# A change to a kernel

A Trainium2 kernel in raw Bass. Each change is traced through the code before it is run; then its result is given, and at the end why.

## The inputs

From the reference program:

~~~python
D_MODEL = 1024
BATCH = 1
SEQ = 512
DEPTH = 1
N_META = 16
BLOCK_Q = 128
EPS = 1e-6
NEG_INF = -1e30
SSM_WIDTH = D_MODEL // 2
SSM_GROUP = 16
SSM_GROUPS = SSM_WIDTH // SSM_GROUP
SSM_STATE = 64
DT_MIN = 1e-3
DT_MAX = 1e-1
ATT_HEADS = 4
QK_DIM = 64
V_DIM = 2 * QK_DIM
ATT_WIDTH = ATT_HEADS * V_DIM
QK_COLS = ATT_HEADS * 2 * QK_DIM
IN_COLS = SSM_WIDTH + 2 * QK_COLS + ATT_WIDTH + 2 * D_MODEL
SPLITS = (SSM_WIDTH,
          SSM_WIDTH + QK_COLS,
          SSM_WIDTH + 2 * QK_COLS,
          SSM_WIDTH + 2 * QK_COLS + ATT_WIDTH,
          SSM_WIDTH + 2 * QK_COLS + ATT_WIDTH + D_MODEL)
D_FF = ((8 * D_MODEL // 3 + 127) // 128) * 128
CONV_W = 3
DEPTH_2 = 2
GLA_HEADS = 4
GLA_DK = D_MODEL // 2 // GLA_HEADS
GLA_DV = D_MODEL // GLA_HEADS
GLA_GATE_RANK = 16
GLA_TAU = 16.0
GLA_CHUNK = 64
NSA_HEADS = 16
NSA_GROUPS = 4
NSA_HPG = NSA_HEADS // NSA_GROUPS
NSA_HEAD_DIM = D_MODEL // NSA_HEADS
CMP_BLOCK = 32
CMP_STRIDE = 16
CMP_HIDDEN = 256
SLC_BLOCK = 64
def setup_inputs(seed=0):
    out = dict(first_inputs(seed))
    for name, value in second_inputs(seed + 1).items():
        if name != "x":
            out[name + "_2"] = value
    return out
def setup_inputs(seed=0):
    import zlib
    import numpy as np
    out = dict(_drawn_inputs(seed))
    spreads = {}
    factors = {'ssm_a_re': 200.0,
     'ssm_glu_b': 8.0,
     'conv_b': 3.193,
     'gla_norm_g_2': 3.464,
     'nsa_cmp_pe_2': 3.792,
     'ssm_a_im': 10.739,
     'ssm_log_dt': 2.73,
     'ssm_b_re': 11.721,
     'ssm_b_im': 19.061,
     'ssm_c_re': 11.363,
     'ssm_c_im': 14.065}
    for name, (base, spread) in spreads.items():
        noise = np.random.default_rng([zlib.crc32(name.encode()), seed]).standard_normal(out[name].shape)
        drawn = base * np.exp(spread * noise) if base else spread * noise
        out[name] = __import__('jax').numpy.asarray(drawn.astype(out[name].dtype))
    for name, factor in factors.items():
        out[name] = (out[name] * factor).astype(out[name].dtype)
    return out
~~~

## The kernel

This version passes the check below. Parts that the changes do not touch are left out, as marked.

~~~python
from contextlib import ExitStack, contextmanager
import itertools
import math
import numpy as np
import concourse.bass as bass
from concourse import mybir
F32 = mybir.dt.float32
I32 = mybir.dt.int32
U32 = mybir.dt.uint32
F32R = mybir.dt.float32r
BF16 = mybir.dt.bfloat16
ALU = mybir.AluOpType
ACT = mybir.ActivationFunctionType
AX = mybir.AxisListType
P = 128
D = 1024
KD = D // P
SEQ = 512
META = 16
T1 = SEQ + META
HALF = T1 // 2
TT = SEQ // P
# ... lines 23 to 32 left out
GH = 4
NH = 16
NG = 4
NCMP = 31
NE = 16
# ... lines 38 to 40 left out
NB = SEQ // P + NGRP - 1
# ... lines 42 to 46 left out
NX = SEQ // P - 1
SPLITS = 5
def constants():
# ... lines 50 to 66 left out
    pos = np.arange(SEQ).reshape(TT, P)
# ... lines 68 to 71 left out
    s["restart"] = np.broadcast_to((np.arange(SEQ) % 64 != 0).astype(np.float32), (P, SEQ))
# ... lines 73 to 83 left out
    s["cos"], s["sin"] = rope(np.arange(SEQ))
# ... lines 85 to 94 left out
    thr = [[[128.0 * k if g2 < g else 1e9 for k in range(1, SEQ // P)] for g2 in range(NGRP)] for g in range(NGRP)]
# ... lines 96 to 121 left out
        self.place, self.before, self.last, self.n_ring = [], [], [None] * RING, 0
# ... lines 123 to 191 left out
class Router:
    def __init__(self, K, tag, layer, xT, bank):
        self.K, self.nc, self.ps, self.xT, self.bank, self.base = K, K.nc, K.ps, xT, bank, K.n_normed
# ... lines 195 to 204 left out
        self.hi_done, self.lo_done = K.sems(tag, "hi_done", "lo_done")
        self.loaded, self.padded, self.turned, self.evac, self.evac_v, self.part_done, self.part_out, self.lg_done, self.rh_done, self.rl_done = K.sems(
            tag, "loaded", "padded", "turned", "evac", "evac_v", "part_done", "part_out", "lg_done", "rh_done", "rl_done")
    def keep_warm(self, n, bank, c0=0):
# ... lines 209 to 231 left out
    def load(self, pool):
        self.nc.gpsimd.memset(self.wr[:, :, NE:32], 0.0).then_inc(self.padded, 1)
        pool.dma_start(self.wr[:, :, 0:NE], self.K.A["moe_w_router_2"].rearrange("(k p) e -> p k e", p=P)).then_inc(self.loaded, 16)
        pool.dma_start(self.pick[:], self.K.const(2, "pick")).then_inc(self.loaded, 16)
# ... lines 236 to 246 left out
    def partial(self, pe, u):
        if u == 0:
            pe.wait_ge(self.loaded, 32)
# ... lines 250 to 283 left out
    def scalar_end(self, act, junk, centred):
# ... lines 285 to 291 left out
        self.K.square_root(act, 0, junk, centred)
        self.K.square_root(act, 1, junk, centred)
        self.round_x(act, 0)
        self.K.square_root(act, 2, junk, centred)
# ... lines 296 to 298 left out
        self.K.square_root(act, 3, junk, centred)
# ... lines 300 to 314 left out
def dense(x):
    return x[:].rearrange("p k c -> p (k c)")[:, 0:KD * SEQ].rearrange("p (k c) -> p k c", k=KD)
# ... lines 317 to 328 left out
class Program:
    def __init__(self, nc, A, places1, places2, root):
        self.nc, self.A, self.p1, self.p2, self.root, self.stage_sems = nc, A, places1, places2, root, []
        self.offset = {}
        self.ps = root.enter_context(nc.psum_tensor("ps", [P, 8, 512], F32))
# ... lines 334 to 342 left out
        self.W = Weights(self.ring, self.sems("slab_landed", *range(RING + EXTRA)), self.sem("slab_used"))
# ... lines 344 to 363 left out
    def sems(self, tag, *names):
        return [self.sem(f"{tag}_{x}") for x in names]
# ... lines 366 to 411 left out
        A = self.A
# ... lines 413 to 461 left out
    def norm_stage(self, tag, gam, bet, dstT=None, dstT_lo=None, to_dram=None):
        nc, ps, W, h, st = self.nc, self.ps, self.W, self.h, self.lst
        with self.new_stage() as ctx:
            normed, turned, evac, lo_out, own = self.sems(tag, "normed", "turned", "evac", "lo_out", "own")
# ... lines 466 to 507 left out
    def residual(self, link, t, new, centred, scale=ALPHA):
        st, y = self.lst, self.h[:, t, :].rearrange("p (a c) -> p a c", a=2)
        link(self.nc.vector.scalar_tensor_tensor(y, y, scale, new, ALU.mult, ALU.add, accum_out=st[:, 3, t:t + 1]))
        self.nc.vector.tensor_scalar(st[:, 4, t:t + 1], st[:, 3, t:t + 1], -1 / D, None, ALU.mult).then_inc(centred, 1)
    def squares(self, act, junk, centred):
        for t in range(TT):
            act.wait_ge(centred, t + 1)
# ... lines 515 to 526 left out
    def square_root(self, act, t, junk, centred):
        lst = self.lst
        act.wait_ge(centred, t + 1)
# ... lines 530 to 535 left out
    def norm_tile(self, dve, link, t, tmp, gam, bet, centred):
        x, lst = self.h[:, t, :], self.lst
        dve.wait_ge(centred, t + 1)
# ... lines 539 to 569 left out
    def front_stage(self, m):
        nc, ps, W, A, h = self.nc, self.ps, self.W, self.A, self.h
        with self.new_stage() as ctx:
# ... lines 573 to 605 left out
            x_in, u_in, t_in, y_stored = (self.sems("fr_" + n, *range(c)) for n, c in (("x_in", 6), ("u_in", 4), ("t_in", 4), ("y_stored", 4)))
            (a_in, c_in, b_in, g_in, m_in, lam_in, zeroed, start, a_turned, sin_in, sin_out, padded, c_turned, c_out, rs, normed, turned, evac, low,
             lam_sum, lam_exp, proj_out, v_read, vt_built, vt_done, vt_out, r_built, k_done, k_out, x_done, x_out, x_read,
             s_out, y_done, y_out, sq_done, r_done, q_out, u_stored, k_stored, own, actown) = self.sems(
                "fr", "a_in", "c_in", "b_in", "g_in", "m_in", "lam_in", "zeroed", "start", "a_turned", "sin_in", "sin_out", "padded", "c_turned",
# ... lines 611 to 620 left out
            a_loads = [(an[:, 0], A["ssm_a_re"].rearrange("o (j g) p -> (o j) (g p)", g=2)),
                       (an[:, 1], A["ssm_a_im"].rearrange("o (j g) p -> (o j) (g p)", g=2)),
                       (ldt, A["ssm_log_dt"][0].partition_broadcast(P))]
# ... lines 624 to 629 left out
            lam_loads = [(lam4[:, i, :], A[n][0].partition_broadcast(P)) for i, n in enumerate(("lam_q1", "lam_k1", "lam_q2", "lam_k2"))]
# ... lines 631 to 773 left out
            def _(act):
                for to, frm in a_loads:
                    act.dma_start(to, frm).then_inc(a_in, 16)
                act.preload_act_table_set("natural_log_exp_and_others")
                act.wait_ge(zeroed, 4)
# ... lines 779 to 798 left out
                for what, i in moves:
# ... lines 800 to 846 left out
                    elif what == "k":
                        act.wait_ge(k_done, i + 1)
                        if i == 0:
                            act.wait_ge(zeroed, 4)
# ... lines 851 to 863 left out
            def _(pool):
                nc.gpsimd.memset(eps, EPS).then_inc(zeroed, 1)
                nc.gpsimd.memset(st[:, 0, :], 0.0).then_inc(zeroed, 1)
                nc.gpsimd.memset(Kp[:], 0.0).then_inc(zeroed, 1)
                nc.gpsimd.memset(bpad[:], 0.0).then_inc(zeroed, 1)
                for t in range(TT):
                    pool.wait_ge(x_in[1 + t], 16)
                for to, frm in b_loads:
                    pool.dma_start(to, frm).then_inc(b_in, 16)
                for to, frm in lam_loads:
                    pool.dma_start(to, frm).then_inc(lam_in, 16)
                for to, frm in m_loads:
                    pool.dma_start(to, frm).then_inc(m_in, 16)
# ... lines 877 to 918 left out
            def _(dve):
# ... lines 920 to 1023 left out
                dve.wait_ge(zeroed, 4)
# ... lines 1025 to 1135 left out
            def _(sp):
                for n, (to, frm) in enumerate(x_loads):
                    sp.dma_start(to, frm).then_inc(x_in[n], 16)
                for to, frm in c_loads:
                    sp.dma_start(to, frm).then_inc(c_in, 16)
                sp.dma_start(g1, A["norm1_g"][0].partition_broadcast(P)).then_inc(g_in, 16)
                W.send(sp)
    def attend_stage(self, m):
        nc, ps, W = self.nc, self.ps, self.W
# ... lines 1145 to 1153 left out
        with self.new_stage() as ctx:
# ... lines 1155 to 1160 left out
            m_done, s_done, s_read, maxed, exped, w_done, t_done, t_out, o_done, o_out, own = self.sems(
# ... lines 1162 to 1166 left out
            def _(pe):
                def attention(it):
# ... lines 1169 to 1187 left out
                    if 0 <= u < N:
# ... lines 1189 to 1193 left out
                        for b in range(i + 1):
                            n, c0 = KT[b]
                            to = ps[0:n, 2, 0:nq] if b == 0 else ps[:, 3, P * (b - 1):P * (b - 1) + nq]
                            ins = nc.tensor.transpose(to, w[0:nq, u % 2, c0:c0 + n], self.ident[0:nq, 0:nq])
# ... lines 1198 to 1304 left out
            def _(pool):
# ... lines 1306 to 1309 left out
                for to, frm in m["mx_loads"]:
                    pool.dma_start(to, frm).then_inc(m["mx_loaded"], 16)
# ... lines 1312 to 1317 left out
    def mix_stage(self, m):
        nc, ps, W, A, h = self.nc, self.ps, self.W, self.A, self.h
        with self.new_stage() as ctx:
# ... lines 1321 to 1326 left out
            mean128, gb, sub, loads, loaded = m["mean128"], m["gb"], m["sub"], m["mx_loads"], m["mx_loaded"]
            eps = sb(ctx, "mx_eps", [P, 1])
            sq = h[:].rearrange("p t d -> p (t d)")[:, 0:H1 * T1].rearrange("p (a c) -> p a c", a=H1)
            (start, sq_done, r_done, at_done, at_hi, at_lo, y_hi, y_lo, ys_done, ys_hi, ys_lo, mx_hi, m_out, u_out,
             dve_out, gated, x_in, own, actown) = self.sems(
# ... lines 1332 to 1339 left out
            xs0, xs1 = self.over("fd_xs0", [P, 2, SEQ], "n2_g"), self.over("fd_xs1", [P, 2, 2, SEQ], "uT", (FFN_LINE - self.offset["uT"]) % LINE)
            xh0 = self.over("fd_xh0", [P, 2, SEQ], "mx_yl", 2 * T1 * 4 + (FFN_LINE - self.offset["mx_yl"] - 2 * T1 * 4) % LINE)
# ... lines 1342 to 1344 left out
            def glu(i, n=1):
                y, i = (gT, i) if i < 16 else (g_more, i - 16)
                return y[:, i:i + n, 0:SEQ]
            (loaded2, h_added, rs, normed, turned, xt_hi, xt_lo, o_read, a_done, a_out, b_done, c_done, ge_done, g_done, f_hi, f_lo,
             xs_hi, xs_lo, dn_read, y_done, y_added, x_turned, x_hi, x_lo, o_done) = self.sems(
                "ff", "loaded", "h_added", "rs", "normed", "turned", "xt_hi", "xt_lo", "o_read", "a_done", "a_out", "b_done", "c_done",
                "ge_done", "g_done", "f_hi", "f_lo", "xs_hi", "xs_lo", "dn_read", "y_done", "y_added", "x_turned", "x_hi", "x_lo", "o_done")
            loads2 = [(g2[:], A["norm2_g"][0].partition_broadcast(P))]
# ... lines 1353 to 1376 left out
            def _(pe):
# ... lines 1378 to 1384 left out
                pe.wait_ge(loaded, 16 * len(loads))
# ... lines 1386 to 1495 left out
            def _(act):
# ... lines 1497 to 1503 left out
                act.wait_ge(loaded, 16 * len(loads))
                for i in range(4):
# ... lines 1506 to 1508 left out
                    nc.scalar.activation(sg[:, i % 2].rearrange("p (a c) -> p a c", a=2), pair(at["u", i]), ACT.Sigmoid,
                                         bias=gb[:, i:i + 1]).then_inc(u_out, 1)
# ... lines 1511 to 1586 left out
            def _(pool):
# ... lines 1588 to 1592 left out
                for to, frm in loads2:
                    pool.dma_start(to, frm).then_inc(loaded2, 16)
            @block.vector
            def _(dve):
# ... lines 1597 to 1606 left out
                dve.wait_ge(loaded, 16 * len(loads))
# ... lines 1608 to 1673 left out
                for it in range(FT + 1):
                    if it:
                        F.lo(dve, it + 2)
                    if it < FT:
# ... lines 1678 to 1681 left out
                        link(V.tensor_scalar(c_[:, s], a[:, 2:2 + SEQ], cw[:, 0, it:it + 1], cw[:, 3, it:it + 1], ALU.mult, ALU.add))
                        link(V.scalar_tensor_tensor(c_[:, s], a[:, 3:3 + SEQ], cw[:, 1, it:it + 1], c_[:, s], ALU.mult, ALU.add))
                        V.scalar_tensor_tensor(c_[:, s], a[:, 4:4 + SEQ], cw[:, 2, it:it + 1], c_[:, s], ALU.mult, ALU.add).then_inc(c_done, 1)
# ... lines 1685 to 1707 left out
    def first_block(self, x):
        A, sb = self.A, self.sb
        with ExitStack() as at:
            flat = self.h[:].rearrange("p t d -> p (t d)")
            m = {"hT": x[0], "hlo": x[1], "uT": sb(at, "uT", [P, 4, T1]), "mlam": sb(at, "mlam", [P, 1]),
                 "v": flat[:, 0:2560].rearrange("p (b c) -> p b c", b=TT + 1),
                 "oT": flat[:, 2560:2560 + H1 * T1].rearrange("p (a c) -> p a c", a=H1), "qkT": self.sb_line(at, "qkT", [P, 8, T1], FFN_LINE)}
            ws = self.sb_line(at, "mx_ws", [P, 2, 2, 2048], FFN_LINE)
            hi_done, lo_done, m["proj_done"], m["gate_done"], m["gate_out"], m["pr_done"], m["mx_done"], m["mx_lo"], m["y_in"], m["mx_loaded"], m["alibi_in"] = self.sems(
                "mx", "hi_done", "lo_done", "proj_done", "gate_done", "gate_out", "pr_done", "mx_done", "mx_lo", "y_in", "loaded", "alibi_in")
            f = {z[0:2]: c for c, z in enumerate(FRONT)}
            turn = {z: c for c, z in enumerate(mix_turns())}
            read = [(m["proj_done"], f["p", 2 * i + 1] + 1) for i in range(6)] + [(m["proj_done"], f["t", 5 * j + 4] + 1) for j in range(2)]
            read += [(m["gate_done"], 4 * q + 4) for q in range(8)] + [(m["pr_done"], turn["u", 3] + 1)]
            read += [(m["pr_done"], turn[z, i] + 1) for z in "sa" for i in (3, 7)]
            homes, free_by = Split.in_turn(ws, 21, read)
            m["alibi"] = sb(at, "xs_alibi", [P, T1])
            m["ws"], m["read"] = ws, read
            with ExitStack() as fr:
                m["S"] = Split(self.W, self.nc, homes, self.n_in + self.n_glu + self.n_so + self.n_ao + self.n_o, [2048] * 25,
                               hi_done, lo_done, free_by)
                self.front_stage(m)
            m["gT"] = sb(at, "gT", [P, 16, T1])
            m["mean128"], m["gb"], m["sub"] = sb(at, "mean128", [P, P]), sb(at, "mx_gb", [P, 4]), sb(at, "mx_sub", [P, 1])
            m["mx_loads"] = [(m["mean128"][:], self.const(1, "mean128")),
                             (m["gb"][:], A["ssm_glu_b"].rearrange("o (t p) -> p (o t)", p=P)),
                             (m["sub"][:], A["subln_g"].rearrange("o p -> p o"))]
            m["spare"] = self.over("ws_qkT", [P, 2, 2048], "qkT")[:]
            wide = self.over("ws_gT", [P, 2, 4224], "gT")
            homes += [ws[:, 1], m["spare"]] + [wide[:, i, 0:4096].rearrange("p (y c) -> p y c", y=2) for i in (1, 0)]
            free_by += [read[19], None, (m["mx_done"], KD), (m["mx_lo"], KD)]
            self.attend_stage(m)
            self.mix_stage(m)
    def gla_project(self, m):
        nc, ps, W, A, h = self.nc, self.ps, self.W, self.A, self.h
        with self.new_stage() as ctx:
# ... lines 1744 to 1750 stand in the diff
            X, e = m["xT"][:, 0:GH], m["xT"][:, GH:2 * GH]
            junk, tmp = nc.alloc_sbuf_tensor_at("gl_junk", [P, D], F32, offset=154176)[:], h[:, TT, :]
            zeros = rT[:, 0:4]
            mn = m["o"][:, 0:GH]
            spare = h[:, TT, :]
            Sm, mask, mean, rr = spare[:, 0:128].rearrange("p (a c) -> p a c", a=2), spare[:, 128:192], spare[:, 192:320], spare[:, 320:832]
            state = kt[:, 0:2].rearrange("p a (b c) -> p (a b) c", c=256)
            gn = sb(ctx, "gl_gn", [P, 2])
            eps = sb(ctx, "gl_eps", [P, 1])
            ws = self.sb_line(ctx, "gp_ws", [P, 2, 2, 2048], 0)
            sq = kt[:, 2:4]
            loaded, start, qk_done, qk_out, low_done, low_out, z_done, z_out, e_done, cs_done, eb_done, dd_done, et_done, \
                v_read, v_done, v_out, r_done, r_out, hi_done, lo_done, e_free, own, actown, kt_done, kt_out, s_done, s_out, kv_done, st_done, \
                o_done, o_out, sq_done, sq_sum, mean_done, mean_out, rs, o_ready, oh_done, ol_done, go_read, y_done, y_out = self.sems(
                    "gp", "loaded", "start", "qk_done", "qk_out", "low_done", "low_out", "z_done", "z_out", "e_done",
# ... lines 1766 to 1774 stand in the diff
                      free_by)
            bank = (5, 6, 7, 0, 1, 2, 3, 4)
            units = [(hd, p) for hd in range(GH) for p in range(4)]
            N = len(units)
            turns = range(-2, N + 3)
# ... lines 1780 to 1786 stand in the diff
            block = ctx.enter_context(nc.Block())
            def rows(n):
                return slice(64 * (n % 2), 64 * (n % 2) + 64)
            def head_of(it):
                return (it - 6) // 4 if 6 <= it <= N + 2 and (it - 6) % 4 == 0 else None
# ... lines 1792 to 1801 stand in the diff
                        pe.wait_ge(z_out, i - 3)
                    self.fm_product3(w, (i % 2) * P, x, ps[:, bank[i], :], qk_done)
                self.tm_product3(pe, S, 5, 4, x, v_read, v_done, lambda t: pe.wait_ge(qk_out, (5, 7, 8, 8)[t]))
                def groups(it):
                    if it < 0:
                        pe.wait_ge(e_free, 1)
                        pe.wait_ge(v_out, it + 4)
                        for hd in (2 * it + 4, 2 * it + 5):
                            for t in range(TT):
                                ins = nc.tensor.transpose(ps[:, 2 + hd, P * t:P * t + P], kt[:, hd, t * P:(t + 1) * P], self.ident[:])
                            ins.then_inc(kt_done, 1)
                        yield
                    if 0 <= it < N:
                        hd, p = units[it]
                        if it == 0:
                            pe.wait_ge(kt_out, GH)
                        else:
                            pe.wait_ge(s_out, it)
                        for n in (2 * p, 2 * p + 1):
                            c = slice(64 * n, 64 * n + 64)
                            ins = nc.tensor.matmul(ps[rows(n), 2, 0:64], kn[:, hd, c], qd[:, hd, c], start=True, stop=True)
                        ins.then_inc(s_done, 1)
                        if it:
                            pe.wait_ge(st_done, 2 * it)
                        for n in (2 * p, 2 * p + 1):
                            nc.tensor.matmul(ps[:, 4 + n % 2, 0:256], ktok[rows(n), p, hd * P:(hd + 1) * P],
                                             v[rows(n), p, 256 * hd:256 * hd + 256], start=True, stop=True).then_inc(kv_done, 1)
                        yield
                    if 1 <= it <= N:
                        hd, p = units[it - 1]
                        pe.wait_ge(s_out, it)
                        pe.wait_ge(st_done, 2 * it - 1)
                        if it == 1:
                            pe.wait_ge(v_out, TT)
                        else:
# ... lines 1837 to 1856 left out
                    n_step = 0
                    for n_pass, x_pass in enumerate(passes[it]):
                        j, k = divmod(x_pass, 24)
                        if k == 0:
                            w = S.both(pe, 9 + j // 2, slab_view(KD, 256))
                            if j >= 2:
                                pe.wait_ge(r_out, j - 1)
                            else:
                                pe.wait_ge(v_out, 1)
                        a, b = THREE[k % 3]
                        k //= 3
                        ins = nc.tensor.matmul(ps[:, j % 2, :], w[a][:, k, (j % 2) * P:(j % 2) * P + P], x[b][:, k].bitcast(F32R),
                                               start=(k == 0 and a == b), stop=(k == KD - 1 and a == 1))
                        if k == KD - 1 and a == 1:
                            ins.then_inc(r_done, 1)
                        if n_step * len(passes[it]) <= total * n_pass and n_step < total:
                            next(todo)
                            n_step += 1
                    for _ in todo:
                        pass
                def bank_free(t):
                    if t == 0:
                        pe.wait_ge(r_out, 8)
                    elif t == 1:
                        pe.wait_ge(st_done, 2 * N)
                    elif t == 2:
                        pe.wait_ge(o_out, N)
                    else:
                        pe.wait_ge(s_out, N)
                        pe.wait_ge(mean_out, GH)
                self.out_product3(pe, S, 13, lambda a, k: (oh[:, GH * (k % 2) + k // 2], ol[:, k])[a], ybank,
                                  lambda hd: pe.wait_ge(ol_done, 2 * hd + 2), bank_free, go_read, y_done, lambda: R.turn(pe, 0))
                R.after_product(pe)
            @block.scalar
            def _(act):
# ... lines 1892 to 1898 stand in the diff
                link = Chain(act, actown)
                def evacuate(i):
                    act.wait_ge(qk_done, i + 1)
                    nc.scalar.copy((qd if i < 4 else kt)[:, i % 4, :], ps[:, bank[i], :]).then_inc(qk_out, 1)
                for hd in range(GH):
                    act.wait_ge(z_out, hd + 1)
                    link(nc.scalar.activation(e[:, hd], e[:, hd], ACT.Exp, scale=-1.0))
                    nc.scalar.activation(e[:, hd], e[:, hd], ACT.Ln, bias=one[:]).then_inc(e_done, 1)
                for i in range(4):
                    evacuate(i)
                    if i % 2:
                        S.hi(act, 3 + i // 2)
                for hd in range(GH):
                    act.wait_ge(cs_done, hd + 1)
                    nc.scalar.activation(e[:, hd], X[:, hd], ACT.Exp, scale=1 / 16).then_inc(eb_done, 1)
                    act.wait_ge(dd_done, hd + 1)
                    nc.scalar.activation(kn[:, hd], X[:, hd], ACT.Exp, scale=-1 / 16).then_inc(eb_done, 1)
                    nc.scalar.activation(mn[:, hd], mn[:, hd], ACT.Exp, scale=-1 / 16).then_inc(et_done, 1)
                for i in range(4, 8):
                    evacuate(i)
                    if i % 2:
                        S.hi(act, 3 + i // 2)
                for q in range(7, 10):
                    S.hi(act, q)
                act.wait_ge(e_free, 1)
                for t in range(TT):
                    act.wait_ge(v_done, t + 1)
                    nc.scalar.copy(v[:, t, :].rearrange("p (a c) -> p a c", a=2), ps[:, 2 * t:2 * t + 2, :]).then_inc(v_out, 1)
                S.hi(act, 10)
                for it in range(-2, N + 5):
                    if it < 0:
                        for hd in (2 * it + 4, 2 * it + 5):
                            act.wait_ge(kt_done, hd + 1)
                            nc.scalar.copy(ktok[:, :, hd * P:(hd + 1) * P], ps[:, 2 + hd, :].rearrange("p (t c) -> p t c", t=TT)).then_inc(kt_out, 1)
# ... lines 1933 to 1941 left out
                            nc.scalar.activation(sq, oT[:, 2 * hd:2 * hd + 2], ACT.Square).then_inc(sq_done, 1)
                    for j in tiles_of[it]:
                        act.wait_ge(r_done, j + 1)
                        nc.scalar.activation(rT[:, j], ps[:, j % 2, :], ACT.Silu).then_inc(r_out, 1)
                        if j % 2:
                            S.hi(act, 11 + j // 2)
                    hd = head_of(it)
                    if hd is not None:
                        act.preload_act_table_set("natural_log_exp_and_others")
                        act.wait_ge(mean_done, hd + 1)
                        if hd:
                            act.wait_ge(o_ready, 2 * hd)
                        nc.scalar.activation(rr, ps[:, 3, :], ACT.Ln, bias=eps[:]).then_inc(mean_out, 1)
                        act.wait_ge(mean_out, hd + 1)
                        nc.scalar.activation(rr, rr, ACT.Exp, scale=-0.5).then_inc(rs, 1)
                    hd = head_of(it - 2)
                    if hd is not None:
                        for a in range(2):
                            act.wait_ge(o_ready, 2 * hd + a + 1)
                            nc.scalar.copy(oh[:, GH * a + hd].bitcast(F32R), oT[:, 2 * hd + a]).then_inc(oh_done, 1)
                act.wait_ge(r_out, 8)
                R.hi_ahead(act, 0)
                R.hi_ahead(act, 1)
                for q in range(15, 17):
                    S.hi(act, q)
                act.preload_act_table_set("natural_log_exp_and_others")
                act.wait_ge(y_done, 1)
                R.scalar_end(act, junk, centred)
            @block.vector
            def _(dve):
                link = Chain(dve, own)
                V = nc.vector
                V.memset(one[:], 1.0).then_inc(start, 1)
                V.memset(eps[:], LN_EPS).then_inc(start, 1)
                V.memset(mean, 1 / 256).then_inc(start, 1)
# ... lines 1977 to 1982 stand in the diff
                    link(V.tensor_scalar(X[:, hd], ps[:, 1 + hd, :], bg[:, hd:hd + 1], None, ALU.add))
                    link(V.tensor_scalar(mn[:, hd], X[:, hd], 0.0, None, ALU.min))
                    V.scalar_tensor_tensor(e[:, hd], mn[:, hd], -2.0, X[:, hd], ALU.mult, ALU.add).then_inc(z_out, 1)
                S.lo(dve, 2)
                for hd in range(GH):
                    dve.wait_ge(e_done, hd + 1)
                    dve.wait_ge(z_out, GH)
                    link(V.tensor_tensor(mn[:, hd], mn[:, hd], e[:, hd], ALU.subtract))
                    V.tensor_tensor_scan(X[:, hd], restart, mn[:, hd], 0.0, ALU.mult, ALU.add).then_inc(cs_done, 1)
                    dve.wait_ge(cs_done, hd + 1)
                    c3 = X[:, hd].rearrange("p (n t) -> p n t", t=64)
                    V.tensor_tensor(mn[:, hd].rearrange("p (n t) -> p n t", t=64), c3,
                                    c3[:, :, 63:64].broadcast_to([P, 8, 64]), ALU.subtract).then_inc(dd_done, 1)
                for q in range(3, 7):
                    S.lo(dve, q)
                dve.wait_ge(qk_out, 8)
                for hd in range(GH):
                    if hd == 2:
                        S.lo(dve, 7)
                    dve.wait_ge(eb_done, 2 * hd + 2)
                    V.tensor_copy(m["dec"][:, hd, :], e[:, hd].rearrange("p (n t) -> p n t", t=64)[:, :, 63]).then_inc(own, 1)
                    V.scalar_tensor_tensor(qd[:, hd], qd[:, hd], float(P) ** -0.5, e[:, hd], ALU.mult, ALU.mult).then_inc(own, 1)
                    V.tensor_tensor(kn[:, hd], kt[:, hd], kn[:, hd], ALU.mult).then_inc(own, 1)
                    link.n += 3
                    dve.wait_ge(own, link.n)
                    dve.wait_ge(et_done, hd + 1)
                    ins = V.tensor_tensor(kt[:, hd], kt[:, hd], mn[:, hd], ALU.mult)
                    if hd < GH - 1:
                        link(ins)
                    else:
                        ins.then_inc(e_free, 1)
                for q in range(8, 11):
                    S.lo(dve, q)
                for it in range(N + 6):
                    if it < N:
# ... lines 2018 to 2031 left out
                                if n % 2 and it:
                                    dve.wait_ge(o_done, it)
                                V.scalar_tensor_tensor(new, state[:, n % 4], m["dec"][:, hd, n:n + 1], ps[:, 4 + n % 2, 0:256],
                                                       ALU.mult, ALU.add).then_inc(st_done, 1)
                    if head_of(it + 1) is not None:
                        dve.wait_ge(sq_done, head_of(it + 1) + 1)
                        V.tensor_tensor(sq[:, 0], sq[:, 0], sq[:, 1], ALU.add).then_inc(sq_sum, 1)
                    for j in tiles_of[it]:
                        if j % 2:
                            S.lo(dve, 11 + j // 2)
                    hd = head_of(it - 1)
                    if hd is not None:
                        dve.wait_ge(rs, hd + 1)
                        for a in range(2):
                            y = oT[:, 2 * hd + a]
                            link(V.scalar_tensor_tensor(y, y, gn[:, a:a + 1], rr, ALU.mult, ALU.mult))
                            dve.wait_ge(r_out, 2 * hd + a + 1)
                            V.tensor_tensor(y, y, rT[:, 2 * hd + a], ALU.mult).then_inc(o_ready, 1)
                    hd = head_of(it - 3)
                    if hd is not None:
                        for a in range(2):
                            dve.wait_ge(oh_done, 2 * hd + a + 1)
                            V.tensor_tensor(ol[:, 2 * hd + a].bitcast(F32R), oT[:, 2 * hd + a], oh[:, GH * a + hd], ALU.subtract).then_inc(ol_done, 1)
                R.lo_ahead(dve, 0)
                R.lo_ahead(dve, 1)
                for q in range(15, 17):
                    S.lo(dve, q)
                link(V.memset(self.lneps[:], LN_EPS))
                link(V.memset(self.lst[:], 0.0))
                for t in range(TT):
                    dve.wait_ge(y_done, t + 1)
                    self.residual(link, t, ps[:, ybank[t]:ybank[t] + 2, :], centred)
                    if t == 0:
                        dve.wait_ge(self.ln_in, 32 * self.n_ln)
                    self.norm_tile(dve, link, t, tmp, m["gb"][:, 0], m["gb"][:, 1], centred)
                R.vector_end(dve)
            @block.gpsimd
            def _(pool):
                for to, frm in loads:
                    pool.dma_start(to, frm).then_inc(loaded, 16)
                pool.wait_ge(st_done, 2 * N)
                for to, frm in m["ln_loads"]:
                    pool.dma_start(to, frm).then_inc(self.ln_in, 16)
                pool.wait_ge(r_done, 8)
                R.load(pool)
                pool.wait_ge(o_ready, 2 * GH)
                zero = zeros[:, 0:2].rearrange("p a c -> p (a c)")
                nc.gpsimd.memset(zeros, 0.0).then_inc(zeroed, 1)
                pool.wait_ge(zeroed, 1)
                for blk in range(2, NB):
                    pool.dma_start(self.x_slots[P * blk:P * (blk + 1), :], zero).then_inc(self.zeros_in, 16)
                pool.dma_start(self.y_slots[P * (NB - 2):P * NB, :].rearrange("(b p) d -> p b d", p=P),
                               zeros.rearrange("p (b a) c -> p b (a c)", b=2)).then_inc(self.zeros_in, 16)
                pool.dma_start(self.g_slots.rearrange("(b p) e -> p b e", p=P), zero[:, 0:NB * EG].rearrange("p (b e) -> p b e", e=EG))\
                    .then_inc(self.zeros_in, 16)
            @block.sync
            def _(sp):
                W.send(sp)
    def moe_stage(self, tag, units, next_held, xT, yb, first, ln_loads, br, mc, R):
        nc, ps, W, A, h = self.nc, self.ps, self.W, self.A, self.h
        with self.new_stage() as ctx:
            sb = self.sb
            s, biased, sel, w, gate = (sb(ctx, f"{tag}_{n}", [P, TT * NE]) for n in ("s", "biased", "sel", "w", "gate"))
            beats = sb(ctx, tag + "_beats", [P, 4, 16, 4])
            top, high = sb(ctx, tag + "_top", [P, 16, 3]), sb(ctx, tag + "_high", [P, 16, 2])
            gs, eq, over = (sb(ctx, f"{tag}_{n}", [P, 16]) for n in ("gs", "eq", "over"))
            gm = sb(ctx, tag + "_gm", [P, 2, TT])
            gsel = sb(ctx, tag + "_gsel", [P, 20], BF16)
            wsum = sb(ctx, tag + "_wsum", [P, 2, TT])
            c0 = self.p2["before"][0]
            before, blockno, home_of, thr, further, first_of = (
                mc[:, self.p2[n][0] - c0:self.p2[n][1] - c0] for n in ("before", "block", "home", "thr", "further", "first"))
            slots_ = sb(ctx, tag + "_slots", [P, 2 * P])
            slots = slots_[:]
            earlier, ones = sb(ctx, tag + "_earlier", [P, P], BF16), sb(ctx, tag + "_ones", [P, P], BF16)
            above = sb(ctx, tag + "_above", [P, NGRP * NGRP * NX])
# ... lines 2108 to 2125 left out
            hot, xp_done, xp_out, gate_done, gw_done, aown = self.sems(
# ... lines 2127 to 2129 left out
            hot_done, hot_out, yh_out, yl_out, back_done, centred = self.sems(
                tag, "hot_done", "hot_out", "yh_out", "yl_out", "back_done", "centred")
# ... lines 2132 to 2135 left out
            turned_hot = [hot_flat[:, SEQ:2 * SEQ], hot_flat[:, 0:SEQ]]
# ... lines 2137 to 2140 left out
            (loaded, ones_set, s_out, g_done, cum_done, gid_done, slot_done, sent, xt_done, xt_hi, xt_lo,
             slab_read, sg_out, h_done, t_done, t_hi, t_lo, d_done, y_out, y_in, h_out, own) = self.sems(
                tag, "loaded", "ones_set", "s_out", "g_done", "cum_done", "gid_done", "slot_done",
                "sent", "xt_done", "xt_hi", "xt_lo", "slab_read", "sg_out", "h_done", "t_done",
                "t_hi", "t_lo", "d_done", "y_out", "y_in", "h_out", "own")
            x_in, y_stored = self.sems(tag + "_x_in", 0, 1), self.sems(tag + "_y_stored", 0, 1)
            loads = [(slots, self.const(2, "slots"))]
# ... lines 2148 to 2285 left out
            def _(act):
# ... lines 2287 to 2382 left out
                self.squares(act, xb[:, 0, 0:D], centred)
            @block.gpsimd
            def _(pool):
# ... lines 2386 to 2403 left out
                for to, frm in ln_loads:
                    pool.dma_start(to, frm).then_inc(ln_in, 16)
            @block.vector
            def _(dve):
# ... lines 2408 to 2442 left out
                link(V.tensor_tensor(by4(biased, TT), by4(s, TT), br[:].unsqueeze(1).broadcast_to([P, TT, NE]), ALU.add))
# ... lines 2444 to 2467 left out
                dve.wait_ge(loaded, 16 * len(loads))
# ... lines 2469 to 2546 left out
                for t in range(TT):
                    dve.wait_ge(back_done, t + 1)
                    self.residual(link, t, returned(t), centred, 1.0)
                self.centre_first(dve, link, yb[:, 0])
            @block.sync
            def _(sp):
                for to, frm in loads:
                    sp.dma_start(to, frm).then_inc(loaded, 16)
# ... lines 2555 to 2559 left out
    def second_block(self, out, held):
        A, sb = self.A, self.sb
        with ExitStack() as ctx:
            c0, c1 = self.p2["before"][0], self.p2["first"][1]
            mc, br = sb(ctx, "moe_consts", [P, c1 - c0]), sb(ctx, "moe_br", [P, NE])
            xT = sb(ctx, "xT", [P, KD, SEQ])
            gb = sb(ctx, "ln_gb", [P, 2, D])
            g, b = gb[:, 0], gb[:, 1]
            h = self.h
            self.lst, self.lneps = sb(ctx, "ln_stats", [P, 5, TT]), sb(ctx, "ln_eps", [P, 1])
            def ln_loads(i, j):
                return [(g, A["ln_g_2"][i, j].partition_broadcast(P)), (b, A["ln_b_2"][i, j].partition_broadcast(P))]
            self.recycle_semaphores()
            with ExitStack() as gl:
                m = {"mc": mc, "mc_from": A["const2"][:, c0:c1], "br": br, "xT": xT, "gb": gb, "v": xT[:].rearrange("p (t a) c -> p t (a c)", t=TT),
                     "xh": dense(held.x[0]), "xl": dense(held.x[1])}
                with ExitStack() as first:
                    m.update({n: sb(first, "g_" + n, [P, c, SEQ]) for n, c in (("o", KD), ("qd", GH), ("kn", GH))})
                m.update({n: sb(gl, "g_" + n, [P, c, SEQ]) for n, c in (("ol", KD), ("oh", KD), ("r", KD), ("kt", GH))})
                m["dec"] = sb(gl, "dec", [P, GH, 8])
# ... lines 2580 to 2582 left out
            self.moe_stage("m0", self.n_moe[0], self.n_moe[1][NGRP * EG][0], xT, gb, True, ln_loads(0, 1), br, mc, m["router"])
            self.W.extra = None
            self.recycle_semaphores()
            self.nsa(xT, gb, ln_loads(1, 0))
            self.moe_stage("m1", self.n_moe[1], None, xT, gb, False, ln_loads(1, 1), br, mc, self.router)
            self.norm_stage("l3", g, b, to_dram=out[0])
    def nsa(self, xT, gb, next_loads):
        sb = self.sb
        m = {"xT": xT, "gb": gb, "ln_loads": next_loads}
        with ExitStack() as at:
            m.update({"qT": sb(at, "nqT", [P, KD, SEQ]), "kd": sb(at, "nkd", [P, 2, NG, SEQ]),
# ... lines 2594 to 2597 left out
            with ExitStack() as cc:
                m.update({"o": sb(cc, "no_o", [P, TT, D]), "xh": sb(cc, "nxh", [P, KD, SEQ]), "xl": sb(cc, "nxl", [P, KD, SEQ])})
# ... lines 2600 to 2607 left out
    def nsa_project(self, m):
        nc, ps, W, A, h = self.nc, self.ps, self.W, self.A, self.h
        with self.new_stage() as ctx:
            sb = self.sb
            x, kd = (m["xh"], m["xl"]), m["kd"]
            raw, t2 = (m["gb"][:, i].rearrange("p (a c) -> p a c", a=2) for i in range(2))
            cos, sin = h[:, TT, 0:SEQ], h[:, TT, SEQ:2 * SEQ]
# ... lines 2615 to 2619 left out
            loaded, pr_done, raw_out, sw_done, rope_done, kc_out, dup, paired, own, cosd, g_done, g_out, g_turned, v_done, v_out, hi_done, lo_done = \
                self.sems("np", "loaded", "pr_done", "raw_out", "sw_done", "rope_done", "kc_out", "dup", "paired", "own", "cos_done",
                          "g_done", "g_out", "g_turned", "v_done", "v_out", "hi_done", "lo_done")
            normed, turned, x_hi, x_lo = self.sems("np", "normed", "turned", "x_hi", "x_lo")
            loads = [(cos, self.const(2, "cos")), (sin, self.const(2, "sin")), (swap[:], self.const(2, "swap"))]
            loads += [(pe_[64 * g:64 * g + 64, :], A["nsa_cmp_pe_2"].rearrange("o t d -> d (o t)")) for g in range(2)]
# ... lines 2626 to 2641 left out
            def _(pe):
# ... lines 2643 to 2674 left out
                for it in range(NT + 1):
# ... lines 2676 to 2688 left out
                    if u >= 0 and tiles[u][0] == "rope":
                        r = nrope[u]
                        if r == 0:
                            pe.wait_ge(loaded, 16 * len(loads))
# ... lines 2693 to 2736 left out
            def _(dve):
                link = Chain(dve, own)
                V = nc.vector
                def norm(t):
                    if t >= 2:
                        self.centre(dve, link, m["gb"][:, 0], t)
                    V.scalar_tensor_tensor(h[:, t, :], h[:, t, :], self.lst[:, 2, t:t + 1], m["gb"][:, 1], ALU.mult, ALU.add).then_inc(normed, 1)
# ... lines 2744 to 2763 left out
                dve.wait_ge(loaded, 16 * len(loads))
# ... lines 2765 to 2801 left out
            def _(pool):
                for to, frm in loads:
                    pool.dma_start(to, frm).then_inc(loaded, 16)
            @block.sync
            def _(sp):
                W.send(sp, self.n_nq[0] + 1)
                for kv in range(2):
                    sp.wait_ge(kc_out, 2 * kv + 2)
                    for half in range(2):
                        for gp in range(2):
                            for e in range(2):
                                for u in range(2):
                                    to = m["kpair"][kv][half][64 * e:64 * e + 64, 0:1024].rearrange("p (t g n) -> p g t n", t=8, g=NG)
                                    sp.dma_start(to[:, 2 * u + gp], kc[64 * gp:64 * gp + 64, kv, half, u, e, :]
# ... lines 2816 to 2825 left out
    def nsa_compress(self, m):
        nc, ps, W, A = self.nc, self.ps, self.W, self.A
        with self.new_stage() as ctx:
# ... lines 2829 to 2839 left out
            loaded, h_done, h_out, turned, h1_out, rep_done, k_done, k_out, sw_done, v_done, v_out, zeroed, own = self.sems(
                "cm", "loaded", "h_done", "h_out", "turned", "h1_out", "rep_done", "k_done", "k_out", "sw_done", "v_done", "v_out",
                "zeroed", "own")
# ... lines 2843 to 2848 left out
            loads = [(w2k[:, :, 0:64], w2), (w2k[:, :, 64:128], w2),
# ... lines 2850 to 2854 left out
            def _(pe):
# ... lines 2856 to 2877 left out
                pe.wait_ge(loaded, 16 * len(loads))
# ... lines 2879 to 2892 left out
            def _(act):
                for to, frm in loads:
                    act.dma_start(to, frm).then_inc(loaded, 16)
                for to, frm in tables:
                    act.dma_start(to, frm).then_inc(t_loaded, 16)
# ... lines 2898 to 2906 left out
                act.wait_ge(zeroed, 2)
# ... lines 2908 to 2913 left out
            def _(pool):
                nc.gpsimd.memset(h1v[:], 0.0).then_inc(zeroed, 1)
                nc.gpsimd.memset(m["vc"][:], 0.0).then_inc(zeroed, 1)
            @block.vector
            def _(dve):
# ... lines 2919 to 2925 left out
                dve.wait_ge(loaded, 16 * len(loads))
                dve.wait_ge(zeroed, 2)
# ... lines 2928 to 2947 left out
    def nsa_attention(self, m):
        nc, ps, W = self.nc, self.ps, self.W
        with self.new_stage() as ctx:
# ... lines 2951 to 2956 left out
            pT = m["gb"][:].rearrange("p s (e c) -> p s e c", e=2)
            oh, ol = (sb(ctx, "na_" + n, [P, KD, SEQ]) for n in ("oh", "ol"))
# ... lines 2959 to 2961 left out
            s_done, maxed, exped, scaled, t_done, t_out, pv_done, o_done, hi_out, lo_out, \
                hi_done, lo_done, w_read, y_done, centred, own = self.sems(
                    "na", "s_done", "maxed", "exped", "scaled", "t_done", "t_out",
                    "pv_done", "o_done", "hi_out", "lo_out", "hi_done", "lo_done", "w_read", "y_done", "centred", "own")
            c_zeroed, c_read, c_shifted, c_exped, c_scaled = self.sems("nc", "zeroed", "read", "shifted", "exped", "scaled")
# ... lines 2967 to 3047 left out
            def _(act):
# ... lines 3049 to 3085 left out
                R.scalar_end(act, junk, centred)
            @block.vector
            def _(dve):
# ... lines 3089 to 3147 left out
                for t in range(TT):
                    dve.wait_ge(y_done, t + 1)
                    self.residual(link, t, ps[:, 2 * t:2 * t + 2, :], centred)
                    if t == 0:
                        dve.wait_ge(self.ln_in, 32 * self.n_ln)
                    self.norm_tile(dve, link, t, tmp, m["gb"][:, 0], m["gb"][:, 1], centred)
                R.vector_end(dve)
            @block.gpsimd
            def _(pool):
# ... lines 3157 to 3160 left out
                for to, frm in m["ln_loads"]:
                    pool.dma_start(to, frm).then_inc(self.ln_in, 16)
# ... lines 3163 to 3179 left out
def kernel(**inputs):
# ... lines 3181 to 3186 left out
    arrays, A = {}, {}
# ... lines 3188 to 3192 left out
        A[name] = nc.dram_tensor(f"in_{name}", a.shape, _mybir.dt.from_np(a.dtype), kind="ExternalInput").ap()
    out = nc.dram_tensor("out", (1, SEQ, D), F32, kind="ExternalOutput").ap()
# ... lines 3195 to 3197 left out
~~~

## The check

Each version is built for the chip and then run in the instruction-level simulator with its race detector on. The run must end, and the outputs must be finite and agree with the reference within bounds. A version can fail by a data race, a semaphore race, a deadlock, NaN or inf, wrong values, a read of memory that it has not written, or a refusal by the build. The simulator fills memory that was never written with NaN and refuses most reads of bytes that still belong to an earlier tile. The race detector takes semaphore waits and drains, with what follows from them, as order. Queue order serves between TensorE's matmuls and transposes, except in the row-tile case below; on another engine it does not order a compute instruction's write after an earlier compute instruction's read, whatever the distance. It also counts as data races, when nothing orders them, two engines on one PSUM bank and 32-partition quadrant, reads included; two matmuls from different row tiles of one tiling mode into one bank and quadrant; and two Pool instructions in which different Q7 cores both read or both write the same 16 partitions, the cores being counted from each operand's start partition. A wait on an engine's compute instruction covers its earlier compute instructions. Most reads of SBUF or PSUM bytes last written under another tensor's name are refused, padding included.

## Change 1, to the kernel above

~~~diff
--- before.py
+++ after.py
@@ -1744,7 +1744,8 @@
             sb = self.sb
             x, qd, kn, kt, rT, oT = (m["xh"], m["xl"]), m["qd"], m["kn"], m["kt"], m["r"], m["o"]
             v, oh, ol = m["v"], m["oh"], m["ol"]
-            glow, wup, restart = m["gb"][0:16, 0, 0:SEQ], m["gb"][0:16, 0, SEQ:2 * SEQ], m["gb"][:, 1, 0:SEQ]
+            restart = m["gb"][:, 1, 0:SEQ]
+            glow, wup = ([m["gb"][32 * g:32 * g + 16, 0, a:a + n] for g in range(GH)] for a, n in ((0, SEQ), (SEQ, P)))
             ktok = m["gb"][:].rearrange("p a (b c) -> p (a b) c", c=512)
             bg = sb(ctx, "gl_bg", [P, GH])
             one = sb(ctx, "gl_one", [P, 1])
@@ -1766,9 +1767,10 @@
                     "cs_done", "eb_done", "dd_done", "et_done", "v_read", "v_done", "v_out", "r_done", "r_out",
                     "hi_done", "lo_done", "e_free", "own", "act_own", "kt_done", "kt_out", "s_done", "s_out", "kv_done", "st_done",
                     "o_done", "o_out", "sq_done", "sq_sum", "mean_done", "mean_out", "rs", "o_ready", "oh_done", "ol_done", "go_read", "y_done", "y_out")
-            loads = [(m["mc"][:], m["mc_from"]), (m["br"][:], A["moe_b_router_2"].partition_broadcast(P)), (wup, A["gla_w_gate_up_2"][0]), (bg[:], A["gla_b_gate_2"].rearrange("o (t p) -> p (o t)", p=P)),
+            loads = [(m["mc"][:], m["mc_from"]), (m["br"][:], A["moe_b_router_2"].partition_broadcast(P)), (bg[:], A["gla_b_gate_2"].rearrange("o (t p) -> p (o t)", p=P)),
                      (restart, self.const(2, "restart")), (mask, self.const(2, "glamask")),
                      (gn[:], A["gla_norm_g_2"].rearrange("o (a p) -> p (o a)", p=P))]
+            loads += [(wup[hd], A["gla_w_gate_up_2"][0, :, hd * P:(hd + 1) * P]) for hd in range(GH)]
             homes, free_by = Split.in_turn(ws, 17, [(low_done, 1)] + [(qk_done, 2 * i + 2) for i in range(4)] + [(v_read, i + 1) for i in range(3)]
                                            + [(v_done, TT)] + [(r_done, 2 * i + 2) for i in range(4)] + [(go_read, i + 1) for i in range(3)])
             S = Split(W, nc, homes, self.n_glow + self.n_gqk + self.n_gv + self.n_gr + self.n_go, [KD * 16] + [2048] * 16, hi_done, lo_done,
@@ -1780,7 +1782,7 @@
             passes = {it: range(192 * n // len(turns), 192 * (n + 1) // len(turns)) for n, it in enumerate(turns)}
             tiles_of = {it: [j for j in range(8) if it in passes and 24 * j + 23 in passes[it]] for it in range(-2, N + 6)}
             ybank = (0, 4, 6, 2)
-            centred, zeroed = self.sems("gl", "centred", "zeroed")
+            centred, zeroed, low_out_v = self.sems("gl", "centred", "zeroed", "low_out_v")
             self.zeros_in = self.sem("zeros_in")
             self.next_ln(2 * TT)
             R = m["router"] = Router(self, "r0", 0, m["xT"], ybank)
@@ -1792,10 +1794,11 @@
             @block.tensor
             def _(pe):
                 self.fm_product3(S.both(pe, 0, slab_view(KD, 16)), 0, x, ps[0:16, 0, :], low_done, m=16)
-                pe.wait_ge(low_out, 1)
+                pe.wait_ge(low_out, 2)
+                pe.wait_ge(low_out_v, 2)
                 pe.wait_ge(loaded, 16 * len(loads))
                 for hd in range(GH):
-                    nc.tensor.matmul(ps[:, 1 + hd, :], wup[:, hd * P:(hd + 1) * P], glow, start=True, stop=True).then_inc(z_done, 1)
+                    nc.tensor.matmul(ps[:, 1 + hd, :], wup[hd], glow[hd], start=True, stop=True).then_inc(z_done, 1)
                 for i in range(8):
                     w = S.both(pe, 1 + i // 2, slab_view(KD, 256))
                     if i >= 4:
@@ -1892,7 +1895,8 @@
                 S.hi(act, 0)
                 S.hi(act, 1)
                 act.wait_ge(low_done, 1)
-                nc.scalar.copy(glow, ps[0:16, 0, :]).then_inc(low_out, 1)
+                for g in range(2):
+                    nc.scalar.copy(glow[g], ps[0:16, 0, :]).then_inc(low_out, 1)
                 S.hi(act, 2)
                 act.preload_act_table_set("natural_log_exp_and_others")
                 act.wait_ge(start, 3)
@@ -1977,6 +1981,9 @@
                 link(V.memset(Sm, 0.0))
                 S.lo(dve, 0)
                 S.lo(dve, 1)
+                dve.wait_ge(low_done, 1)
+                for g in range(2, GH):
+                    V.tensor_copy(glow[g], ps[0:16, 0, :]).then_inc(low_out_v, 1)
                 dve.wait_ge(loaded, 16 * len(loads))
                 for hd in range(GH):
                     dve.wait_ge(z_done, hd + 1)
~~~

### Trace

1. The hunks, in order.
   - Hunk 1: `glow` and `wup` become four-entry lists of 16-partition views in `m["gb"]`, row 0, at partitions 0, 32, 64 and 96. Columns 0:512 hold `glow` and 512:640 hold `wup`. `restart` is unchanged.
   - Hunk 2: the single `wup` load becomes four loads of 128 columns each, appended to `loads`.
   - Hunk 3: a new semaphore, `low_out_v`.
   - Hunk 4: PE waits `low_out` 2 and `low_out_v` 2. Matmul `hd` uses `wup[hd]` and `glow[hd]`, into bank 1+hd.
   - Hunk 5: ScalarE copies `ps[0:16, 0, :]` into `glow[0]` and `glow[1]`, raising `low_out` twice.
   - Hunk 6: VectorE waits `low_done` 1, then copies `ps[0:16, 0, :]` into `glow[2]` and `glow[3]`, raising `low_out_v` twice.

2. Shapes and views. For hd=3, `wup[3]` is `gb[96:112, 0, 512:640]`, shape [16,128], and `glow[3]` is `gb[96:112, 0, 0:512]`, shape [16,512]. The product is [128,512], one 2 KiB bank of fp32. Lhs and rhs both start at partition 96, and the four starts 0/32/64/96 are the row positions the Trainium skill allows for TensorE tiles. The columns loaded for head hd are `hd * P:(hd + 1) * P`, the same slice that the old matmul took. The values are unchanged.

3. Load counting. Before: mc, br, wup, bg, restart, mask, gn make 7 loads, with a target of 112. After: mc, br, bg, restart, mask, gn plus 4 make 10, with a target of 160. PE and VectorE both wait `16 * len(loads)`, and the Pool loop sends every entry, so the target follows the list. Each DMA writes rows 32g to 32g+15, columns 512:640. The copies write columns 0:512 of the same rows, so no bytes overlap. `restart` lies in the other half of `gb`, so it is disjoint as well.

4. Do the new rows of `gb` get reused early? `ktok` covers all of `gb` and is written by ScalarE at it=-2 and it=-1, after `act.wait_ge(e_free, 1)`. VectorE raises `e_free` after it waited `z_done` for each head, hence after all four matmuls read `glow` and `wup`. That chain closes the reuse for rows 32 to 111 as well as row 0.

5. Row tiles on PE. The four matmuls sit in row tiles 0, 32, 64 and 96. Their outputs are `ps[:, 1 + hd, :]`, banks 1, 2, 3 and 4, all different. The race of two row tiles into one bank and quadrant is therefore not met among them. Does any product share a bank with a small one straight after? The i=0..2 products use banks 5, 6 and 7, and i=3 uses bank 0. From i=4 on, banks 1 to 4 are entered behind `pe.wait_ge(z_out, i - 3)`, so i=4 waits z_out 1 before bank 1. VectorE's read of bank 1 for hd=0 came after z_done 1. Ordered.

6. PE waits. `low_out` reaches 2 from ScalarE alone and `low_out_v` reaches 2 from VectorE alone, so no wait can be met by a mixture. VectorE gets to its copies after `S.lo(dve, 1)`, where the old code also put it before its load wait. `low_done` is raised by the first product, which needs split 0 only as far as the printed code shows. Could VectorE's split 1 depend on PE work that is blocked by `low_out_v`? The list passed to `Split.in_turn` for `homes, free_by` begins with `(low_done, 1)`, so the earliest reader release is the first product itself, which precedes PE's new waits. The Split body is left out. No cycle shows in the printed lines.

7. Bank 0 reads. The product writes `ps[0:16, 0, :]` and raises `low_done` to 1. ScalarE then runs:
   - `S.hi(act, 0)`, `S.hi(act, 1)`, `act.wait_ge(low_done, 1)`
   - copy g=0, copy g=1, both reading bank 0, partitions 0 to 15, quadrant 0.

   VectorE runs:
   - `S.lo(dve, 0)`, `S.lo(dve, 1)`, `dve.wait_ge(low_done, 1)`
   - copy g=2, copy g=3, both reading the same bank and quadrant.

   Both engines are released by the same increment. The question is whether any wait puts one pair behind the other.

8. Candidates for that order. VectorE never waits on `low_out`; the only waiter on it is PE. ScalarE never waits on `low_out_v`; again only PE does. Could the split handshake serve? `S.lo(dve, 1)` can depend on ScalarE's `S.hi(act, 1)`, but that instruction stands before ScalarE's copies, so it orders nothing about the copies. `S.hi(act, 2)` stands after ScalarE's copies, and VectorE's `S.lo(dve, 2)` stands after its own copies and after the z loop. In the other direction, ScalarE's `act.wait_ge(start, 3)` comes after its copies and concerns memsets only. ScalarE's `act.wait_ge(z_out, hd + 1)` is also later. No edge links the two pairs in either direction.

9. Does reading alone matter? The Trainium skill's PSUM page states that two engines on one bank and 32-partition quadrant at once raise `PSUM_COLLISION`, with ScalarE read against VectorE read included. The check counts the same as a data race, reads included. A [16,512] copy takes hundreds of nanoseconds on each engine and both are freed by one semaphore. The missing order stands in the code whatever the timing.

10. Other operands. ScalarE and VectorE read PSUM partitions 0 to 15 and write SBUF rows starting at 32, 64 and 96 as fp32. Each copy has one PSUM input, so VectorE's limit of one PSUM tensor input holds. A build objection is not indicated. The later write to bank 0 at i=3 stands behind PE's waits on both counters, so no write-after-read fault arises there. One more semaphore is small, but the total cannot be formed from the printed lines.

11. Weighing. Values, load counts, row tiles and reuse of `gb` hold. The one fault is the pair of reads of bank 0, quadrant 0, by ScalarE and VectorE, both gated only by `low_done` ≥ 1. It comes early in the stage, and nothing printed orders it. The forecast is a data race in the form of a PSUM bank conflict.

Verdict before the run: it fails with a data race (chance of passing: 4 in 100).

### Result

The version failed with a data race.

~~~text
PsumBankConflict: PSUM bank conflict (core 0): Activation READ(ps) and the earlier DVE READ(ps) both use PSUM bank 0, partitions 0-31, and nothing orders them: the earlier instruction is DVE instruction #714 and engine Activation is only synchronized with DVE instructions through #711.
Prior Instruction I-10310 : DVE TensorCopy out=[dt.float32@ln_gb_set+196608:[[2048, 16], [1, 512]]] in=[dt.float32@ps_set:[[4096, 16], [1, 512]]]  update:S[gl_low_out_v]++1
Current Instruction I-10023 : ACT TensorCopy wait:S[gp_low_done]>=1 out=[dt.float32@ln_gb_set:[[2048, 16], [1, 512]]] in=[dt.float32@ps_set:[[4096, 16], [1, 512]]]  update:S[gp_low_out]++1
~~~

## Trying a fix

Steps 7 to 9 found this: DVE #714, the copy raising `gl_low_out_v`, and the Activation copy waiting `gp_low_done` >= 1 both read bank 0, partitions 0-31. Activation is synchronized only through DVE #711. VectorE must wait for both ScalarE copies, `low_out` 2.

~~~diff
--- before.py
+++ after.py
@@ -1982,5 +1982,5 @@
                 S.lo(dve, 0)
                 S.lo(dve, 1)
-                dve.wait_ge(low_done, 1)
+                dve.wait_ge(low_out, 2)
                 for g in range(2, GH):
                     V.tensor_copy(glow[g], ps[0:16, 0, :]).then_inc(low_out_v, 1)
~~~

`low_out` reaches 2 only when both ScalarE copies are complete, and those follow `low_done` 1, so VectorE is ordered after the product and both reads. No later increment touches `low_out`. ScalarE's printed waits before its copies need nothing from VectorE's copies, so no cycle shows; the Split body is left out. The remaining risk is a fault hidden until now, such as in the row-tile matmuls or the later reuse of `gb`. Chance of passing: 89 in 100.

The patched version passed the check.

The run confirms that one wait orders the two pairs of reads, and that the row tiles, load counts and values pass behind it; the patched version was not run on a chip. The patch cures the fault and keeps the whole change. It gives up the overlap of the two pairs. "VectorE must wait" is too strong: ScalarE could instead wait `low_out_v` 2 before its copies.

## Why change 1 failed

The deciding rule, in the check and the message, is that two engines on one PSUM bank and 32-partition quadrant must be ordered, reads included. Before the change a single ScalarE copy read this result and VectorE did not, so no second reader needed ordering.

A chip is exposed too: the Trainium skill's PSUM page reports that overlapping ScalarE and VectorE reads raise `PSUM_COLLISION` and mostly return wrong data. This kernel was not run on a chip.

The trace in hindsight. The forecast was right; steps 7 to 9 decided it.

Two details are false, and one, in step 4, is incomplete:
- Step 4: "rows 32 to 111 as well as row 0". The first view covers rows 0 to 15, and the chain closes the reuse for all of them.
- Step 10: "write SBUF rows starting at 32, 64 and 96". The starts are 0, 32, 64 and 96, with `glow[0]` at 0.
- Step 11: "both gated only by `low_done` ≥ 1". `S.hi` and `S.lo` calls come first, though they do not order the two pairs.

Step 6 rested on the left-out Split body. The failing run settled that no printed or unseen wait orders the named pair, but not values or later stages. The patched version passed the whole check, which bears out the trace's reading of values, load counts, row tiles and the reuse of `gb`.

To carry over. When two engines use one PSUM bank and 32-partition quadrant, reads included, look for a wait, or a chain of waits, that puts one access behind the other. Here the shared wait on the matmul orders each read after the write, but not the two engines' reads with each other.
